# A change to a kernel

A Trainium2 kernel in raw Bass. Each change is traced through the code before it is run; then its result is given, and at the end why.

## The inputs

From the reference program:

~~~python
D_MODEL = 1024
BATCH = 1
SEQ = 1024
DEPTH = 1
MIX_WIDTH = D_MODEL
ATT_WIDTH = MIX_WIDTH // 2
RWKV_WIDTH = MIX_WIDTH - ATT_WIDTH
HD_ATT = 64
H_ATT = ATT_WIDTH // HD_ATT
HD_RWKV = 64
H_RWKV = RWKV_WIDTH // HD_RWKV
Q_LORA = 256
KV_LATENT = 128
IDX_HEADS = 8
IDX_DIM = 64
TOPK_MAX = 256
Q_BLOCK = 128
NUM_BUCKETS = 32
MAX_DISTANCE = 128
DECAY_LORA = 64
AAA_LORA = 64
GATE_LORA = 160
GN_EPS = 64e-5
ATT_COLS = Q_LORA + KV_LATENT + IDX_DIM + IDX_HEADS
RWKV_COLS = 3 * RWKV_WIDTH + DECAY_LORA + AAA_LORA + GATE_LORA
IN_COLS = ATT_COLS + RWKV_COLS
D_FF = -(-8 * D_MODEL // 768) * 256
NORM_EPS = 1e-6
CHUNK = 64
CONV_DIM = D_MODEL // 2
CONV_WIDTH = 3
N_HEADS = 8
NOPE_DIM = 64
ROPE_DIM = 32
V_DIM = 64
Q_LORA_2 = 384
KV_LORA = 256
ROPE_THETA = 10000.0
D_FF_2 = 2816
PLE_DIM = 256
EPS = 1e-6
QK_DIM = NOPE_DIM + ROPE_DIM
SPLIT_SIZES = (CONV_DIM, CONV_DIM, CONV_DIM, Q_LORA_2, KV_LORA, ROPE_DIM, D_MODEL, D_MODEL)
_drawn_inputs = setup_inputs
def setup_inputs(seed=0):
    out = dict(first_inputs(seed))
    for name, value in second_inputs(seed + 1).items():
        if name != "x":
            out[name + "_2"] = value
    return out
def setup_inputs(seed=0):
    import zlib
    import numpy as np
    out = dict(_drawn_inputs(seed))
    spreads = {}
    factors = {'ffn_post_norm': 2.845,
     'q_norm': 4.461,
     'kv_norm': 3.725,
     'idx_k_norm': 5.228,
     'w_decay_up': 8.0,
     'a0': 2.678,
     'k_k': 8.0,
     'ln_x_gain': 3.24,
     'ln_x_bias': 7.032,
     'g_q_lat_2': 8.0,
     'g_kv_lat_2': 8.0,
     'b_ffn_conv_2': 7.71}
    for name, (base, spread) in spreads.items():
        noise = np.random.default_rng([zlib.crc32(name.encode()), seed]).standard_normal(out[name].shape)
        drawn = base * np.exp(spread * noise) if base else spread * noise
        out[name] = __import__('jax').numpy.asarray(drawn.astype(out[name].dtype))
    for name, factor in factors.items():
        out[name] = (out[name] * factor).astype(out[name].dtype)
    return out
~~~

## The kernel

This version passes the check below. Parts that the changes do not touch are left out, as marked.

~~~python
import concourse.bass as bass
from concourse import mybir
import numpy as np
F = mybir.dt.float32
BF = mybir.dt.bfloat16
I32 = mybir.dt.int32
FR = mybir.dt.float32r
ALU = mybir.AluOpType
ACT = mybir.ActivationFunctionType
AX = mybir.AxisListType.X
MUL, ADD, SUB, MAX, POW = ALU.mult, ALU.add, ALU.subtract, ALU.max, ALU.pow
T, D, NT = 1024, 1024, 8
# ... lines 13 to 17 left out
FILL = -3.0e38
# ... lines 19 to 45 left out
    offs, at = {}, 0
# ... lines 47 to 52 left out
    hot = np.zeros((33, 1152), np.float32)
# ... lines 54 to 61 left out
    def up(self, event=None, by=1):
        self.n += by
        if event is not None:
            self.marks[event] = self.n
        return self.sem, by
    def mark(self, event):
        self.marks[event] = self.n
    def at(self, event):
        return self.sem, max(self.marks.get(event, 1), 1) if self.counting else self.marks[event]
    def own(self):
        return self.sem, max(self.n, 1)
    counting = True
class Blank:
    def wait_ge(self, *a, **k):
        return self
    then_inc = dma_start = matmul = transpose = tensor_copy = tensor_tensor = tensor_scalar = wait_ge
    scalar_tensor_tensor = tensor_tensor_reduce = tensor_reduce = activation = memset = wait_ge
    affine_select = reciprocal = tensor_tensor_scan = wait_ge
class Region:
    def __init__(self, nc, base, a, b):
        self.nc, self.base, self.at, self.end = nc, base, a, b
    def take(self, name, *shape, dt=F):
        n = int(np.prod(shape))
        self.at += -self.at % 8
        assert self.at + n <= self.end, (name, self.at, n, self.end)
        bytes_ = 2 if dt == BF else 4
        v = self.nc.alloc_sbuf_tensor_at(name, [128, n * 4 // bytes_], dt, offset=self.base + 4 * self.at).ap()
        self.at += n
        if len(shape) == 2:
            v = v.rearrange("p (a b) -> p a b", a=shape[0])
        if len(shape) == 3:
            v = v.rearrange("p (a b c) -> p a b c", a=shape[0], b=shape[1])
        return v
# ... lines 95 to 99 left out
    def put(self, key, i=None):
        i = self.count % self.n if i is None else i
        self.count += 1
        before = self.held.get(i)
# ... lines 104 to 109 left out
    def free(self, b):
        signal, event = self.until_[b]
        return signal.at(event)
    def until(self, b, signal, event):
        self.until_[b] = (signal, event)
def h8(ap):
    return ap.rearrange("p (h n) -> p h n", h=8)
def b8(ap, n=64):
    return ap.unsqueeze(2).to_broadcast([128, 8, n])
def flat4(ap):
    return ap.rearrange("p q n -> p (q n)")
def bcast(row, n):
    return row.to_broadcast([128, n])
NSLOT = 5
# ... lines 124 to 151 stand in the diff
class Plan:
    pass
def layout(nc, I, out):
    K = Plan()
    K.nc, K.I, K.out = nc, I, out
    table, hot, corner, offs = constants()
    K.offs = offs
    base = -(-nc.sbuf_base // 32) * 32
    TOTAL = 53200
    K.W1 = W1 = TOTAL
    K.W0 = W0 = NSLOT * SLOT + 2664
    K.M0 = M0 = W0 + 8192
    K.HI0 = HI0 = W0 + 16384
    K.region = region = lambda a, b: Region(nc, base, a, b)
    K.psum = nc.alloc_psum_tensor("psum", [128, 4096], F).ap()
    K.T, K.V, K.S, K.G = Signal(nc, "tensor_done"), Signal(nc, "vector_done"), Signal(nc, "scalar_done"), Signal(nc, "pool_done")
    K.D = {}
# ... lines 169 to 174 left out
    K.slots = [region(i * SLOT, (i + 1) * SLOT).take("slot", SLOT) for i in range(NSLOT)]
    K.raws = [region(i * 1024, (i + 1) * 1024).take("raw", 1024) for i in range(4)]
# ... lines 177 to 179 left out
    K.wpairs = [pair(HI0 + 8192 + i * 2048, "wcut", 1024) for i in range(3)]
    K.xpairs = [pair(HI0 + (22528, 14336, 15360, 16384)[i], "xcut", 512) for i in range(4)]
    gl = region(NSLOT * SLOT, W0)
    K.ident, K.cols, K.CF, K.nhalf, K.cst = [gl.take(n, w) for n, w in (
        ("ident", 128), ("cols", 112), ("CF", 176), ("nhalf", 64), ("cst", 16))]
    K.AB = gl.take("AB", 6, 8)
    K.st = gl.take("st", 64)
    K.GB, K.GB2 = gl.take("GB", 1024), gl.take("GBB", 1024)
    K.m8 = gl.take("m8", 8)
    K.C, at = {}, 0
    for n, w in VECTORS:
        K.C[n] = at
        at += w // 128
    K.table = lambda n: I["c_table"][:, offs[n][0]:offs[n][0] + offs[n][1]]
    K.x1d = nc.dram_tensor("x_one", [1024, 1024], F).ap()
    K.x2d = nc.dram_tensor("x_two", [1024, 1024], F).ap()
    K.pd = nc.dram_tensor("p_rows", [1025, 1536], F).ap()
    K.vbd = nc.dram_tensor("bias_rows", [8, 128, 1152], F)
    K.lat_d = nc.dram_tensor("latents", [128, 4096], F).ap()
    scr = region(W1 - 3440, W1)
    K.rows, K.rowsF = scr.take("rows", 128), scr.take("rowsF", 2, 128)
    K.cs, K.csz, K.th, K.sel = scr.take("cs", 8), scr.take("csz", 8, 32), scr.take("th", 8), scr.take("sel", 128)
    K.mrow = [scr.take("mrow", 256) for _ in range(2)]
    K.modc, K.nrow, K.relb = scr.take("modc", 48), scr.take("nrow", 2, 1024), scr.take("relb", 8)
    K.hT = region(W0, M0).take("hT", 8, 1024)
    r = region(M0, HI0)
    K.xt, K.sq = [r.take("xt", 1024) for _ in range(NT)], region(HI0, HI0 + 1024).take("sq", 1024)
    K.mixT = region(M0, HI0).take("mixT", 8, 1024)
    K.spill = region(M0, M0 + 4096).take("spill", 4096)
    def latents(a):
        return (a[:, 0:2048].rearrange("p (q n) -> p q n", q=2), a[:, 2048:3072].rearrange("p (q n) -> p q n", q=8), a[:, 3072:4096])
    K.cqT, K.ckv, K.ckvT = latents(K.spill)
    K.iqT = region(M0 + 4096, HI0).take("iqT", 4, 1024)
    r = region(HI0, W1 - 3440)
    K.scores, K.lora = r.take("scores", 4224), r.take("lora", 3, 1024)
    K.P3 = r.at
    K.stage = [r.take("stage", 8, 256) for _ in range(2)]
    K.rl = [r.take("rl", 1024) for _ in range(2)]
    K.ikT, K.att, K.iw = r.take("ikT", 1024), r.take("att", 8, 456), r.take("iw", 8, 8)
    K.kvB, K.ikB, K.zrow = r.take("kvB", 128), r.take("ikB", 64), r.take("zrow", 12)
    K.oh = r.take("oh", 1152)
    r = region(M0 + 4096, HI0)
    K.counts = [r.take("counted", 512, dt=BF) for _ in range(3)]
# ... lines 223 to 228 stand in the diff
    def five(reg, name, n):
# ... lines 230 to 232 left out
    K.MK, K.XX, K.TX, K.RR = five(lo, "MK", 2), five(lo, "XX", 2), heads(lo, "TX", 2), five(lo, "RR", 3)
    K.T1, later = heads(ph, "T1", 2), [ph.take("Pe", 512) for _ in range(2)]
    assert ph.at == K.P3 + 2048
    K.tmy, K.rowG, K.muV = ph.take("tmy", 512), ph.take("rowG", 2, 512), ph.take("muV", 512)
    assert ph.at == K.P3 + 4096
    K.wlo, K.wg0, K.wg1, K.mk = ph.take("wlo", 512), ph.take("wg", 512), ph.take("wg", 512), ph.take("mk", MASKS)
    K.muB, K.rowB, K.mx, K.prev = ph.take("muB", 1024), ph.take("rowB", 5, 512), ph.take("mx", 1024), ph.take("prev", 1024)
    K.sig, K.aa, K.Pi, K.kk, K.Pm, K.tmp = [ph.take(n, 512) for n in ("sig", "aa", "Pi", "kk", "Pm", "tmp")]
    K.Pes = [ph.take("Pe", 512)] + later
    K.PCs, K.sm, K.bon, K.H = ph.take("PC", 4, 8), ph.take("sm", 6, 8), ph.take("bon", 5, 8), ph.take("state", 4, 64)
    K.LV, K.rT = heads(spare, "LV", 2), [spare.take("rT", 4, 128) for _ in range(2)]
    assert spare.at == SLOT
    K.aT, K.bT, K.kT = [spare.take(n, 4, 128) for n in ("aT", "bT", "kT")]
    K.rT = [spare.take("rT", 4, 128)] + K.rT
    K.UT, K.Z = heads(spare, "UT", 2), heads(spare, "Z", 2)
    assert spare.at == 3 * SLOT
    K.SA = spare.take("SA", 2, 4, 64)
    K.Y, K.ysq, K.prevV = spare.take("Y", 512), spare.take("ysq", 512), spare.take("prevV", 512)
    K.gt = K.ysq
    K.vb, K.bt, K.kn = [[(mlow if i < (3, 3, 2)[k] else spare).take(n, 512) for i in range(4)] for k, n in enumerate(("vrow", "brow", "krow"))]
    mb = offs["cum"][0]
    K.mask = lambda n: K.mk[:, offs[n][0] - mb:offs[n][0] - mb + offs[n][1]]
    K.id64 = K.mask("id64")
    K.mk_src = I["c_table"][:, mb:mb + MASKS]
    r = region(W0, M0)
    K.back = r.take("spill", 4096)
    K.cqT2, K.ckv2, K.ckvT2 = latents(K.back)
    K.wuk, K.wuv = r.take("wuk", 8, 64), r.take("wuv", 8, 64)
    r, mid, last = region(HI0 + 4224, W1), region(2 * SLOT, 4 * SLOT), region(4 * SLOT, 5 * SLOT)
    K.qT1 = [r.take("qTa", 1024) for _ in range(2)]
    K.kT1 = [r.take("kTa", 1024)]
    assert r.at == K.P3
    K.Mh = [r.take("Mh", 1024) for _ in range(2)]
    K.Lg = [r.take("Lg", 1024) for _ in range(2)]
    K.idbf, K.s1 = r.take("idbf", 64, dt=BF), r.take("sa", 4, 8)
    K.Va, K.kT1 = r.take("Va", 8, 512), K.kT1 + [r.take("kTa", 1024)]
# ... lines 269 to 272 left out
    K.pT = [r.take("pT", 8, 128) for _ in range(2)] + [last.take("pT", 8, 128), e.take("pT", 8, 128)]
    K.kmem = lambda name, a, dt=F: region(a, a + 8192).take(name, 8, 1024, dt=dt)
    K.y = K.kmem("y", HI0)
    K.yw = K.kmem("yw", W0)
    K.hTa = K.kmem("hTa", HI0 + 14336)
    K.hi, K.lo = K.kmem("hT_hi", HI0, FR), K.kmem("hT_lo", HI0 + 14336, FR)
    K.f0 = region(W0, W0 + 16384).take("fS", 16, 1024)
    K.f1 = region(4096, 10240).take("fS", 6, 1024)
    K.xbufs = [[region(a + i * 1024, a + i * 1024 + 1024).take("xrow", 1024) for i in range(4)] for a in (4096, HI0 + 18432)]
    K.sqs = [region(a, a + 1024).take("sqq", 1024) for a in (8192, HI0 + 17408)]
    K.hT2 = K.kmem("hTb", W0 + 8192)
    K.hT4 = K.kmem("hTd", W0)
    H0 = W0 + 16384
    lo, r = region(W0, M0), region(H0, W1)
    K.obT, K.qlT, K.kpe = lo.take("obT", 4, 1024), lo.take("qlT", 3, 1024), lo.take("kpe", 8, 32)
    K.kvlT, K.trig = r.take("kvlT", 2, 1024), r.take("trig", 2, 128)
    P8 = r.at
    r = region(H0 + 8192, W1)
    K.lat, K.sq2 = r.take("lat", 8, 672), r.take("sqb", 8, 384)
    K.pos_i, K.pos_f, K.pos, K.invf = r.take("posi", 128), r.take("posf", 128), r.take("pos", 8), r.take("invf", 16)
    K.ang, K.nn, K.rr = r.take("ang", 128), r.take("nn", 128), r.take("rr", 128)
    assert r.at <= H0 + 17408
    K.wlat = [region(0, 3072).take("wlat", 8, 384), region(3072, 5376).take("wlat", 8, 288)]
    r = region(P8, W1)
    K.qkb, K.Vv = r.take("qkb", 8, 384), r.take("Vv", 8, 256)
    K.qT, K.kT2, K.crn = r.take("qT", 4, 1024), r.take("kTb", 4, 1024), r.take("crn", 1024)
    K.ro = region(r.at, W1).take("ro", 4, 512)
# ... lines 300 to 302 left out
    K.Lg2 = [c, last.take("Lgb", 1024), a, b, mid.take("Lgb", 1024), mid.take("Lgb", 1024)]
# ... lines 304 to 318 left out
def bank(K, b, n=1):
    return K.psum[:, b * 512:(b + n) * 512]
# ... lines 321 to 328 left out
def ring_tile(K, key, kt, cols):
    i = K.ring.slot[key]
    return K.slots[i][:, 0:kt * cols].rearrange("p (k c) -> p k c", k=kt), K.D[f"w{i}"]
# ... lines 332 to 341 left out
def proj_sync(sp, K):
# ... lines 343 to 358 left out
    sp.wait_ge(*V.at("relb"))
    sp.dma_start(K.relb[0:32, :], I["rel_bias"]).then_inc(*D["hot"].up(by=16))
# ... lines 361 to 367 stand in the diff
    return 1 if n < 16 else n % 2
def mod_rows(pe, K, key):
    n = MODS.index(key)
    b = mod_bank(n)
    w, landed = ring_tile(K, key, 8, 256)
    pe.wait_ge(*landed.at(key))
    pe.wait_ge(*K.bank.free(b))
    for i in range(2):
        for g in range(4):
            k = 2 * g + i
            mm = pe.matmul(bank(K, b)[32 * g:32 * g + 32, 0:256], K.csz[:, k, :], w[:, k, :], start=i == 0, stop=i == 1,
                           skip_group_check=True)
# ... lines 380 to 387 left out
def mod_sum(pe, K, key, b):
# ... lines 389 to 394 left out
    else:
        pe.wait_ge(*K.bank.free(0))
        for m in range(2):
            cc = key[1] * 8 + key[2] * 2 + m
            mm = pe.matmul(bank(K, 0)[:, cc:cc + 1], K.mrow[n % 2][:, m * 128:(m + 1) * 128], K.sel[:, 0:1], start=True, stop=True,
                           skip_group_check=True)
# ... lines 401 to 404 left out
def token_group(pe, K, b, w, n, t, first=False):
    p = bank(K, b)
    for k in range(8):
        if first:
            pe.wait_ge(*(K.S if k in SCALED_BY_ACT else K.V).at(("hT", k)))
        mm = pe.matmul(p[:, 0:n], K.hT[:, k, t * 128:(t + 1) * 128], w[:, k, 0:n], start=k == 0, stop=k == 7, skip_group_check=True)
    return mm
def proj_tensor(pe, K):
# ... lines 413 to 439 left out
    wb, lb = ring_tile(K, "att b", 8, 200)
    pe.wait_ge(*la.at("att a"))
    pe.wait_ge(*lb.at("att b"))
    for t in range(NT):
        for j, (w, n, E) in enumerate(((wa, 256, V), (wb, 200, S))):
            b = 2 + (2 * t + j) % 6
            pe.wait_ge(*B.free(b))
            token_group(pe, K, b, w, n, t, t == 0 and j == 0).then_inc(*T.up(("att", j, t)))
# ... lines 448 to 474 stand in the diff
            lora_tensor(pe, K, 0, n)
# ... lines 476 to 485 stand in the diff
def round_beside(i):
    n = i - BESIDE
    return (n - 3) // 2 if n >= 3 and n % 2 and i < len(ROW_STEPS) else None
LORA = ("lora a", 0, 128, 6), ("lora a", 128, 128, 2), ("lora b", 0, 32, 4)
def lora_tensor(pe, K, m, n):
    key, a, M, b = LORA[m]
    w, landed = ring_tile(K, key, 8, 256 if key == "lora a" else 32)
# ... lines 493 to 507 left out
def score_tensor(pe, K, t, q, n):
# ... lines 509 to 517 left out
    for o in range(0, W, 512):
        n = min(512, W - o)
        for j in range(2):
            r = slice(64 * j, 64 * j + 64)
            mm = pe.matmul(bank(K, bs[j], 2)[:, o:o + n], K.iqT[r, q, t * 128:(t + 1) * 128], K.ikT[r, o:o + n], start=True, stop=True,
                           skip_group_check=True)
            mm.then_inc(*T.up(("score", t, 2 * q + j)))
    for j in range(2):
        B.until(bs[j], S, ("score", t, 2 * q + j))
        if W > 512:
# ... lines 528 to 538 stand in the diff
        pe.transpose(p[:, 640:768], K.ikk[:, t, :], K.ident).then_inc(*T.up(step))
        B.until(b, V, step)
        B.until(b + 1, S, step)
    elif step[0] == "iq":
        q = step[1]
        w, landed = ring_tile(K, "idx q", 2, 512)
        if q == 0:
            pe.wait_ge(*landed.at("idx q"))
            pe.wait_ge(*V.at(("turn", 7)))
            pe.wait_ge(*S.at(("turn", 7)))
        for k in range(2):
            for half in range(2):
                h = slice(half * 512, (half + 1) * 512)
                mm = pe.matmul(p[:, h], w[:, k, q * 128:(q + 1) * 128], K.cqT[:, k, h], start=k == 0, stop=k == 1, skip_group_check=True)
        mm.then_inc(*T.up(step))
        if q == 3:
            T.mark(("free", "idx q"))
        E = S if q % 2 else V
        B.until(b, E, step)
        B.until(b + 1, E, step)
def row_tensor(pe, K, step, b):
    T, V, S, B = K.T, K.V, K.S, K.bank
    if step[0] == "rkv":
        _, c, t = step
        w, landed = ring_tile(K, ("rkv", c), 8, 256)
        pe.wait_ge(*landed.at(("rkv", c)))
        pe.wait_ge(*B.free(b))
        token_group(pe, K, b, w, 256, t).then_inc(*T.up(step))
        if t == 7:
            T.mark(("free", ("rkv", c)))
        B.until(b, S, step)
    else:
        mod_rows(pe, K, step)
def variance(v, K, dst, ss, n, eps):
    v.tensor_scalar(ss, ss, 1.0 / n, eps, MUL, ADD).then_inc(*K.V.up(dst))
def proj_vector(v, K):
# ... lines 575 to 619 left out
        v.tensor_scalar(K.hT[:, k, :], K.hT[:, k, :], K.AB[:, 0, k:k + 1], K.AB[:, 1, k:k + 1], MUL, ADD).then_inc(*V.up(("hT", k)))
# ... lines 621 to 647 stand in the diff
    K.best = best_rows(v, K)
    for m, steps in enumerate(LORA_PASSES):
# ... lines 650 to 664 stand in the diff
            v.scalar_tensor_tensor(K.AB[:, 2, :], K.modc[:, 32:40], 1.0, K.cols[:, K.C["ffn_pre"]:K.C["ffn_pre"] + 8], ADD, MUL).then_inc(*V.up())
# ... lines 666 to 671 stand in the diff
    L, mu = K.lora[0:M, m, :], K.cols[0:M, K.C["mu"] + m:K.C["mu"] + m + 1]
    v.wait_ge(*K.S.at(("lora", m)))
    v.wait_ge(*V.own())
    v.tensor_tensor(K.lprev[0:M, 1:1024], L[:, 0:1023], L[:, 1:1024], SUB).then_inc(*V.up())
    v.tensor_scalar(K.lprev[0:M, 0:1], L[:, 0:1], -1.0, None, MUL).then_inc(*V.up())
# ... lines 677 to 683 stand in the diff
def counted_by(K, t):
    return K.S if t >= 5 else K.V
def count_rows(v, K, n, candidates):
    V, S = K.V, K.S
    for t in TILES[::-1]:
# ... lines 689 to 712 left out
def best_rows(v, K):
    V, G = K.V, K.G
    count, sign, wanted, power_, part, cand, tmp, over = [K.top[:, i, :] for i in range(8)]
# ... lines 716 to 754 left out
    for i, t in enumerate(TILES):
# ... lines 756 to 767 left out
        v.scalar_tensor_tensor(tied, rank, float(TOP), tied, ALU.is_le, MUL).then_inc(*V.up())
        yield
        v.wait_ge(*V.own())
        v.scalar_tensor_tensor(K.maskb[:, MOFF[t]:MOFF[t] + W], above, -1.0, tied, ADD, ADD).then_inc(*V.up())
# ... lines 772 to 777 stand in the diff
        v.wait_ge(*T.at(step))
        v.tensor_scalar(K.cqT[:, 0, ts_], p[:, 0:128], col(K, "q_norm", 0), None, MUL).then_inc(*V.up())
        v.tensor_scalar(K.cqT[:, 1, ts_], p[:, 128:256], col(K, "q_norm", 1), None, MUL).then_inc(*V.up(step))
    elif step[0] == "iq":
        if step[1] % 2 == 0:
            v.wait_ge(*T.at(step))
            v.tensor_copy(K.iqT[:, step[1], :], p).then_inc(*V.up(step))
# ... lines 785 to 793 left out
def mod_vector(v, K, step, b):
    T, V, D = K.T, K.V, K.D
    if step[1] in (2, 5):
        gi = 0 if step[1] == 2 else 1
        dst = (K.GB, K.GB2)[gi][:, step[2] * 256:(step[2] + 1) * 256]
# ... lines 799 to 806 left out
def proj_scalar(s, K):
# ... lines 808 to 828 left out
    for k in SCALED_BY_ACT:
        s.activation(K.hT[:, k, :], K.hT[:, k, :], ACT.Identity, scale=K.AB[:, 0, k:k + 1],
                     bias=K.AB[:, 1, k:k + 1]).then_inc(*S.up(("hT", k)))
    for g, (j, nm) in enumerate(((2, "mix_post_norm"), (5, "ffn_post_norm"))):
        s.dma_start((K.GB, K.GB2)[g], bcast(I["ada_b"][0:1, j * 1024:(j + 1) * 1024], 1024)).then_inc(*D["gb"].up(by=16))
        s.dma_start(K.nrow[:, g, :], bcast(I[nm][0:1, :], 1024)).then_inc(*D["gb"].up("gb", 16))
    s.dma_start(K.kvB, bcast(I["kv_norm"][0:1, :], 128)).then_inc(*D["m2"].up(by=16))
    s.dma_start(K.ikB, bcast(I["idx_k_norm"][0:1, :], 64)).then_inc(*D["m2"].up("m2", 16))
# ... lines 837 to 855 stand in the diff
        if n == 16:
            lora_scalar(s, K, 0)
    K.sums = best_sums(s, K)
    for m, steps in enumerate(LORA_PASSES):
        if m:
            lora_scalar(s, K, m)
# ... lines 862 to 874 stand in the diff
    s.activation(K.lora[0:M, m, :], bank(K, b, 2)[0:M, :], ACT.Copy).then_inc(*K.S.up(("lora", m)))
def low_scalar(s, K, m):
    L = K.lora[0:(64, 128, 32)[m], m, :]
    s.wait_ge(*K.V.at(("shift", m)))
# ... lines 879 to 884 stand in the diff
        s.wait_ge(*T.at(step))
        s.activation(K.ckvT[:, ts_], p[:, 512:640], ACT.Copy).then_inc(*S.up())
        s.activation(K.ikT[:, ts_], p[:, 640:768], ACT.Copy).then_inc(*S.up(step))
    elif step[0] == "iq":
        if step[1] % 2:
            s.wait_ge(*T.at(step))
            s.activation(K.iqT[:, step[1], :], p, ACT.Copy).then_inc(*S.up(step))
# ... lines 892 to 898 left out
def row_scalar(s, K, step, b):
    if step[0] == "mod":
        return mod_rows_scalar(s, K, step)
    _, c, t = step
    i = 1 - c % 2
    if c >= 2:
        s.wait_ge(*K.D[f"st{i}"].at(c - 2))
    s.wait_ge(*K.T.at(step))
    s.activation(K.stage[i][:, t, :], bank(K, b)[:, 0:256], ACT.Copy).then_inc(*K.S.up(step))
def power(g, K, event, until, dst, src):
    g.wait_ge(*K.V.at(until))
    g.tensor_tensor(dst, src, K.nhalf[:, 0:src.shape[1]], POW).then_inc(*K.G.up(event))
def proj_pool(g, K):
# ... lines 912 to 915 left out
    g.wait_ge(*G.own())
# ... lines 917 to 933 stand in the diff
            g.dma_start(K.pd[1 + a * 128:1 + (a + 4) * 128, 1280:1536].rearrange("(t p) c -> p t c", p=128),
                        K.stage[0][:, a:a + 4, :]).then_inc(*D["st2" if a else "st0"].up((5, a // 4), 16))
        elif step[0] == "rkv" and step[2] == 7:
            c = step[1]
            g.wait_ge(*S.at(("rkv", c, 7)))
            g.dma_start(K.pd[1:1025, c * 256:(c + 1) * 256].rearrange("(t p) c -> p t c", p=128),
# ... lines 940 to 945 stand in the diff
BLOCKS = (2, 4, 8, 16, 32)
# ... lines 947 to 969 stand in the diff
def wide_row(K, name):
    row = K.I[name][0:1].rearrange("o h n -> o (h n)") if name == "r_k" else K.I[name][0:1, :]
    return bcast(row, 512)
def rwkv_rows(sp, K):
    I, D = K.I, K.D
# ... lines 975 to 980 stand in the diff
    sp.wait_ge(*D["st0"].at((5, 0)))
    sp.wait_ge(*D["spill"].at("out"))
    values_load(sp, K, 0)
    sp.wait_ge(*D["late"].at("mu"))
    for i, nme in enumerate(("ln_x_gain", "ln_x_bias")):
# ... lines 986 to 1121 left out
def free_pool(g, K, t, j):
    T, V, G = K.T, K.V, K.G
    s = t % 2
    MT, XT = K.MK[s][:, :, 0, :, :], K.XX[s][:, :, 1, :, :]
    four = lambda a: a.unsqueeze(1).unsqueeze(1).to_broadcast([128, 2, 4, 64])
    if j == 0:
        g.wait_ge(*V.at(("MK", t)))
        g.tensor_tensor(XT, MT, four(K.mask("u1")), MUL).then_inc(*G.up())
        g.wait_ge(*G.own())
        g.tensor_tensor(XT, XT, four(K.id64), ADD).then_inc(*G.up(("XT0", t)))
        if t == 0:
            g.wait_ge(*K.D["st2"].at((5, 1)))
        g.tensor_tensor(K.T1[s], MT, four(K.mask("u2")), MUL).then_inc(*G.up(("T1", t, 2)))
    if j in (3, 5, 7, 9):
        n = BLOCKS[(j - 3) // 2]
        g.wait_ge(*T.at(("TX", t, n)))
        g.tensor_tensor(K.T1[s], MT, four(K.mask(f"u{2 * n}")), MUL).then_inc(*G.up(("T1", t, 2 * n)))
# ... lines 1139 to 1266 left out
def front_tensor(pe, K, t, j):
# ... lines 1268 to 1282 left out
    if j == 3:
        pe.wait_ge(*B.free(7))
        for q in range(4):
            mm = pe.matmul(p[:, q * 2:q * 2 + 2], K.sig[:, q * 128:(q + 1) * 128], K.mask("tot"), start=True, stop=True,
                           skip_group_check=True)
        mm.then_inc(*T.up(("tot", t)))
        B.until(7, S, ("PC", t))
    if j in (5, 6):
        src = ((K.Pes[t % 3], V, "a"), (K.Pm, V, "r"), (K.kn[t % 4], V, "k"), (K.bt[t % 4], G, "b"))
        for i in range(2 * j - 10, 2 * j - 8):
            x_, E, n = src[i]
# ... lines 1294 to 1299 left out
def front_vector(v, K, t, j):
    T, V, S, G, D = K.T, K.V, K.S, K.G, K.D
    sig, aa, kk, tmp, Pe, Pm, Pi, sm, rowB, mx, kn = K.sig, K.aa, K.kk, K.tmp, K.Pes[t % 3], K.Pm, K.Pi, K.sm, K.rowB, K.mx, K.kn[t % 4]
    r_, k_ = mx[:, 0:512], mx[:, 512:1024]
    if j in (0, 1):
        if t:
            if j == 0:
                v.wait_ge(*T.at(("tot", t - 1)))
            else:
                v.wait_ge(*G.at(("brow", t - 1)))
        else:
            v.wait_ge(*D["rb"].at("rb"))
        v.wait_ge(*T.at(("low", t, j)))
        v.tensor_tensor((sig, aa)[j], bank(K, 7), rowB[:, (W0_ROW, A0_ROW)[j], :], ADD).then_inc(*V.up(("low", t, j)))
    if j == 2:
        v.wait_ge(*S.at(("Pi", t)))
# ... lines 1316 to 1318 left out
        v.wait_ge(*G.at(("mixed", t)))
        v.tensor_tensor(mx, mx, K.prev, ADD).then_inc(*V.up(("mx", t)))
    if j == 3:
        v.wait_ge(*V.at(("mx", t)))
# ... lines 1323 to 1350 left out
def front_scalar(s, K, t, j):
    T, V, S, G = K.T, K.V, K.S, K.G
    p = bank(K, 7)
    if j == 0:
        s.wait_ge(*V.at(("low", t, 0)))
        s.activation(K.sig, K.sig, ACT.Tanh, scale=0.5).then_inc(*S.up(("low", t, 0)))
    if j == 1:
        s.wait_ge(*V.at(("low", t, 1)))
        s.activation(K.aa, K.aa, ACT.Tanh, scale=0.5).then_inc(*S.up(("low", t, 1)))
        s.wait_ge(*S.own())
        s.activation(K.aa, K.aa, ACT.Identity, scale=0.5, bias=K.cst[:, 0:1]).then_inc(*S.up(("aa", t)))
    if j == 2:
        if t == 0:
            s.wait_ge(*K.D["mk"].at("mk"))
        s.wait_ge(*T.at(("cum", t)))
        if t:
            s.wait_ge(*T.at(("turned", t - 1, 1)))
            s.wait_ge(*V.at(("krow", t - 1)))
            s.wait_ge(*G.at(("brow", t - 1)))
        s.activation(K.Pm, p, ACT.Exp, bias=K.mask("shift")[:, 0:1]).then_inc(*S.up())
        s.activation(K.Pi, p, ACT.Exp, scale=-1.0, bias=K.mask("shift")[:, 1:2]).then_inc(*S.up(("Pi", t)))
    if j == 3:
        s.wait_ge(*V.at(("Pe", t)))
        s.activation(K.Pes[t % 3], K.Pes[t % 3], ACT.Exp, bias=K.mask("shift")[:, 2:3]).then_inc(*S.up(("Pe", t)))
        s.wait_ge(*T.at(("tot", t)))
        s.activation(K.PCs[:, t % 4, :], p[:, 0:8], ACT.Exp, bias=K.mask("shift")[:, 3:4]).then_inc(*S.up(("PC", t)))
        if t:
            s.wait_ge(*V.at(("bonus", t - 1)))
        s.wait_ge(*V.at(("kk", t)))
        s.activation(K.tmp, K.kk, ACT.Square).then_inc(*S.up(("kk", t)))
    if j in (5, 6):
        for i in range(2 * j - 10, 2 * j - 8):
            dst = (K.aT, K.rT[t % 3], K.kT, K.bT)[i]
            if t:
# ... lines 1385 to 1400 stand in the diff
            g.wait_ge(*D["late"].at("mu"))
        g.tensor_tensor(K.prevV, K.prevV, vt, SUB).then_inc(*G.up())
        g.wait_ge(*G.own())
# ... lines 1404 to 1409 stand in the diff
        g.wait_ge(*V.at(("kn", t)))
        g.tensor_tensor(K.tmp, mx[:, 0:512], K.kn[t % 4], MUL).then_inc(*G.up(("rk", t)))
        g.wait_ge(*G.own())
        g.tensor_tensor(K.tmp, K.tmp, K.rowB[:, RK_ROW, :], MUL).then_inc(*G.up(("rkk", t)))
    if j == 4:
        g.wait_ge(*V.at(("unit", t)))
        if t == 0:
            g.wait_ge(*D["spill"].at("out"))
# ... lines 1418 to 1421 left out
FREE, STATE = 7, 21
# ... lines 1423 to 1447 left out
def rwkv_scalar(s, K):
    for g, tiles in rounds_of():
# ... lines 1450 to 1456 left out
        if g < BEST_ROUNDS:
            for _ in range(best_steps(g)):
                next(K.sums, None)
# ... lines 1460 to 1462 left out
def rwkv_pool(g, K):
    for _, tiles in rounds_of():
        for t, r in tiles:
# ... lines 1466 to 1474 stand in the diff
ATT = [(q, t) for q in range(4) for t in ORDER]
def distances_load(sp, K, h):
    sp.dma_start(K.Mh[h % 4], bass.AP(K.vbd, h * 128 * 1152 + 127, [[1151, 128], [1, 1024]])).then_inc(*K.D[f"toep{h % 4}"].up(h, 16))
# ... lines 1478 to 1490 left out
def query_tensor(pe, K, q, j, b):
# ... lines 1492 to 1498 left out
    else:
        mm = pe.matmul(bank(K, b), K.wuk[:, 2 * q:2 * q + 2, :].rearrange("p a b -> p (a b)"), K.ckvT2[:, hs], start=True, stop=True,
                       skip_group_check=True)
# ... lines 1502 to 1690 left out
def stream_load(sp, K, name, n):
    src, kt, cols = K.streams[name][n]
    N = K.stream_at[name] + n
# ... lines 1694 to 1716 left out
def cut_to(v, K, name, n, last=None):
    N = K.stream_at[name] + n
# ... lines 1719 to 1888 left out
def post_square(s, K, P, t):
    S = K.S
    for h in range(2):
        E = K.row_out[P.rows][P.part][h]
# ... lines 1893 to 1996 left out
    def at(part):
        def hook(eng, K, g, f):
            if g == g0:
                part(eng, K, K.posts[name], t0, f)
        return hook
# ... lines 2002 to 2035 left out
def ffn_tensor(pe, K):
    ffn_start_tensor(pe, K, "ffn", K.posts["p1"])
    for n in range(2 * NM):
# ... lines 2039 to 2041 left out
        E = K.V if n % 2 else K.S
# ... lines 2043 to 2859 left out
~~~

## The check

Each version is built for the chip and then run in the instruction-level simulator with its race detector on. The run must end, and the outputs must be finite and agree with the reference within bounds. A version can fail by a data race, a semaphore race, a deadlock, NaN or inf, wrong values, a read of memory that it has not written, or a refusal by the build. The simulator fills memory that was never written with NaN and refuses most reads of bytes that still belong to an earlier tile. The race detector takes semaphore waits and drains, with what follows from them, as order. Queue order serves between TensorE's matmuls and transposes, except in the row-tile case below; on another engine it does not order a compute instruction's write after an earlier compute instruction's read, whatever the distance. It also counts as data races, when nothing orders them, two engines on one PSUM bank and 32-partition quadrant, reads included; two matmuls from different row tiles of one tiling mode into one bank and quadrant; and two Pool instructions in which different Q7 cores both read or both write the same 16 partitions, the cores being counted from each operand's start partition. A wait on an engine's compute instruction covers its earlier compute instructions. Most reads of SBUF or PSUM bytes last written under another tensor's name are refused, padding included.

## Change 1, to the kernel above

~~~diff
--- before.py
+++ after.py
@@ -124,28 +124,33 @@
 VECTORS = [("c", 1024), ("ada_b", 6144), ("mix_pre", 1024), ("ffn_pre", 1024), ("mix2", 1024), ("ffn2", 1024),
            ("q_norm", 256), ("kv_norm", 128), ("q_lat", 384), ("kv_lat", 256), ("mu", 256), ("mu2", 128),
            ("conv_a", 1536)]
-ROW_LOADS = [("mod", j, q) for j in (0, 1) for q in range(4)] + ["att a", "att b", ("rkv", 0), "idx q", ("rkv", 1), "lora a", "lora b",
+ROW_LOADS = [("mod", j, q) for j in (0, 1) for q in range(4)] + ["att a", "att b", ("rkv", 0), "idx q", "lora a", "lora b", ("rkv", 1),
              ("rkv", 2)]
-LAT_STEPS = [("turn", t) for t in range(NT)] + [("iq", q) for q in range(4)]
+LAT_STEPS = [("rkv", 0, t) for t in range(5)] + [("turn", 0), ("turn", 1), ("rkv", 0, 5), ("turn", 2), ("turn", 3), ("rkv", 0, 6),
+             ("turn", 4), ("turn", 5), ("rkv", 0, 7), ("turn", 6), ("turn", 7)] + [("iq", q) for q in range(4)]
+LAT_BANK, _n = [], [0, 0]
+for _s in LAT_STEPS:
+    _row = _s[0] == "rkv"
+    LAT_BANK.append((6, 7, 0, 1)[_n[1] % 4] if _row else 2 + 2 * (_n[0] % 2))
+    _n[_row] += 1
 SCORES = [(t, q) for t in range(NT - 1, 1, -1) for q in range(4)]
 _mods = [("mod", j, q) for j in (3, 4, 2, 5) for q in range(4)]
 ROW_STEPS, _chunk_done = [], []
 for _c in range(1, 6):
     for _t in range(NT):
         ROW_STEPS.append(("rkv", _c, _t))
-        if (1, 5) <= (_c, _t) < (3, 5):
+        if _c < 4 and (8 * _c - 8 + _t) % 3:
             ROW_STEPS.append(_mods[sum(s[0] == "mod" for s in ROW_STEPS)])
     _chunk_done.append(sum(s[0] == "mod" for s in ROW_STEPS))
 assert [s for s in ROW_STEPS if s[0] == "mod"] == _mods
 for _i, _s in enumerate(_mods):
     ROW_LOADS.append(_s)
     ROW_LOADS += [("rkv", _c + 3) for _c in range(3) if min(_chunk_done[_c] + 2, len(_mods)) == _i + 1]
-SLOT_OF = {_s: (1, 3, 4)[_i % 3] for _i, _s in enumerate(_mods)}
-SLOT_OF.update({("rkv", _c): 2 * (_c % 2) for _c in range(2, 6)})
+SLOT_OF = {_s: 1 + _i % 3 for _i, _s in enumerate(_mods)}
+SLOT_OF.update({("rkv", _c): 4 * (_c % 2) for _c in range(1, 6)})
 MODS = [s for s in ROW_LOADS if s[0] == "mod"]
-ROWS_FIRST = len(LAT_STEPS) // 2
 BESIDE = len(ROW_STEPS) - 2 * NT
-ROW_BANK = [6 + i % 2 if i < ROWS_FIRST else 2 + i % 6 if i < BESIDE else 2 + i % 5 for i in range(len(ROW_STEPS))]
+ROW_BANK = [2 + i % 6 if i < BESIDE else 2 + i % 5 for i in range(len(ROW_STEPS))]
 MOFF = {}
 for _t in range(2, NT):
     MOFF[_t] = sum((u + 1) * 128 for u in range(2, _t))
@@ -223,6 +228,7 @@
     K.over, K.tied, K.rank = r.take("over", 512, dt=BF), r.take("tied", 512, dt=BF), r.take("rank", 1024)
     K.maskb = region(HI0, HI0 + 2112).take("maskb", 2112, dt=BF)
     K.top = region(W1 - 48, W1).take("top", 8, 6)
+    K.sqs3 = [region(a, a + 4 * n).take("squares", 4, n) for a, n in ((K.P3, 256), (K.P3 + 1024, 128), (K.P3 + 1536, 64))]
     K.lprev, K.ikk = K.rl[0], K.rl[1].rearrange("p (t n) -> p t n", t=8)
     lo, ph, spare, mlow = region(W0, M0), region(K.P3, W1 - 48), region(0, NSLOT * SLOT), region(M0, M0 + 4096)
     MASKS = offs["inv"][0] - offs["cum"][0]
@@ -361,7 +367,9 @@
     sp.dma_start(K.oh[0:33, :], I["c_hot"]).then_inc(*D["hot"].up("hot", 16))
     for key in ROW_LOADS:
         ring_load(sp, K, key, *row_weight(K, key))
-        if key == ("rkv", 4):
+        if key == ("rkv", 2):
+            latents_store(sp, K)
+        if key == MODS[10]:
             rwkv_weights(sp, K)
     rwkv_rows(sp, K)
 def mod_bank(n):
@@ -448,27 +456,8 @@
             B.until(b, E, ("att", j, t))
     T.mark(("free", "att a"))
     T.mark(("free", "att b"))
-    w, landed = ring_tile(K, ("rkv", 0), 8, 256)
-    pe.wait_ge(*landed.at(("rkv", 0)))
-    for t in range(NT):
-        b = 2 + (4 + t) % 6
-        pe.wait_ge(*B.free(b))
-        token_group(pe, K, b, w, 256, t).then_inc(*T.up(("rkv", 0, t)))
-        B.until(b, S, ("rkv", 0, t))
-    T.mark(("free", ("rkv", 0)))
-    pe.wait_ge(*D["hot"].at("hot"))
-    for i, o in enumerate(range(0, 1152, 512)):
-        n = min(512, 1152 - o)
-        pe.wait_ge(*B.free(2 + i))
-        mm = pe.matmul(bank(K, 2 + i)[0:8, 0:n], K.relb[0:33, :], K.oh[0:33, o:o + n], start=True, stop=True, skip_group_check=True)
-        B.until(2 + i, S, ("bias", i))
-    mm.then_inc(*T.up("bias"))
-    pe.wait_ge(*V.at("latents"))
-    pe.wait_ge(*V.at("modulation 0"))
-    for i, step in enumerate(LAT_STEPS):
-        lat_tensor(pe, K, step, 2 + 2 * (i % 2))
-        if i % 2:
-            row_tensor(pe, K, ROW_STEPS[i // 2], ROW_BANK[i // 2])
+    for step, b in zip(LAT_STEPS, LAT_BANK):
+        lat_tensor(pe, K, step, b)
     for n, (t, q) in enumerate(SCORES):
         score_tensor(pe, K, t, q, n)
         if n < 16:
@@ -476,10 +465,17 @@
     for m in (1, 2):
         for n in range(16):
             lora_tensor(pe, K, m, n)
-    for i in range(ROWS_FIRST, len(ROW_STEPS) + 1):
+    pe.wait_ge(*D["hot"].at("hot"))
+    for i, o in enumerate(range(0, 1152, 512)):
+        n = min(512, 1152 - o)
+        pe.wait_ge(*B.free(2 * i))
+        mm = pe.matmul(bank(K, 2 * i)[0:8, 0:n], K.relb[0:33, :], K.oh[0:33, o:o + n], start=True, stop=True, skip_group_check=True)
+        B.until(2 * i, S, ("bias", i))
+    mm.then_inc(*T.up("bias"))
+    for i in range(len(ROW_STEPS) + 1):
         if i < len(ROW_STEPS):
             row_tensor(pe, K, ROW_STEPS[i], ROW_BANK[i])
-        if ROW_STEPS[i - 1][0] == "mod":
+        if i and ROW_STEPS[i - 1][0] == "mod":
             mod_sum(pe, K, ROW_STEPS[i - 1], ROW_BANK[i - 1])
         if round_beside(i) is not None:
             front_tensor(pe, K, 0, round_beside(i))
@@ -528,11 +524,15 @@
             B.until(bs[j] + 1, S, ("score", t, 2 * q + j))
 def lat_tensor(pe, K, step, b):
     T, V, S, B = K.T, K.V, K.S, K.bank
+    if step[0] == "rkv":
+        return row_tensor(pe, K, step, b)
     p = bank(K, b, 2)
     pe.wait_ge(*B.free(b))
     pe.wait_ge(*B.free(b + 1))
     if step[0] == "turn":
         t = step[1]
+        if t == 0:
+            pe.wait_ge(*V.at("latents"))
         pe.transpose(p[:, 0:128], K.att[:, t, 0:128], K.ident)
         pe.transpose(p[:, 128:256], K.att[:, t, 128:256], K.ident)
         pe.transpose(p[:, 512:640], K.ckv[:, t, :], K.ident)
@@ -621,27 +621,13 @@
     for t in range(NT):
         v.wait_ge(*T.at(("att", 0, t)))
         v.tensor_copy(K.att[:, t, 0:256], bank(K, 2 + 2 * t % 6)[:, 0:256]).then_inc(*V.up(("att", 0, t)))
-    v.wait_ge(*S.at(("att", 1, 7)))
-    sq = K.stage[0]
-    for j, (a, n, dst) in enumerate(((0, 256, K.att[:, :, 0:256]), (256, 128, K.ckv), (384, 64, K.ikk[:, :, 0:64]))):
-        x_ = K.att[:, :, a:a + n]
-        v.wait_ge(*V.own())
-        v.tensor_tensor(sq[:, :, 0:n], x_, x_, MUL).then_inc(*V.up())
-        v.wait_ge(*V.own())
-        v.tensor_reduce(K.st[:, 0:8], sq[:, :, 0:n], AX, ADD).then_inc(*V.up())
-        v.wait_ge(*V.own())
-        variance(v, K, ("lv", j), K.st[:, 0:8], n, 1e-6)
-        v.wait_ge(*G.at(("lr", j)))
-        v.tensor_tensor(dst, x_, b8(K.st[:, 16:24], n), MUL).then_inc(*V.up())
-    v.wait_ge(*V.own())
-    v.wait_ge(*D["m2"].at("m2"))
-    v.tensor_tensor(K.ckv, K.ckv, K.kvB.unsqueeze(1).to_broadcast([128, 8, 128]), MUL).then_inc(*V.up())
-    v.tensor_tensor(K.ikk[:, :, 0:64], K.ikk[:, :, 0:64], K.ikB.unsqueeze(1).to_broadcast([128, 8, 64]), MUL).then_inc(*V.up())
-    v.wait_ge(*V.own())
-    v.tensor_copy(K.ikk[:, :, 64:128], K.ikk[:, :, 0:64]).then_inc(*V.up())
-    v.tensor_scalar(K.iw, K.att[:, :, 448:456], float(8 ** -0.5 * 64 ** -0.5), None, MUL).then_inc(*V.up("latents"))
-    for i, step in enumerate(LAT_STEPS):
-        lat_vector(v, K, step, 2 + 2 * (i % 2))
+        if 4 <= t < 7:
+            norms_vector(v, K, 0, t - 4)
+    for part in range(3):
+        norms_vector(v, K, 1, part)
+    V.mark("latents")
+    for step, b in zip(LAT_STEPS, LAT_BANK):
+        lat_vector(v, K, step, b)
     for t, q in SCORES:
         score_vector(v, K, t, 2 * q)
         score_vector(v, K, t, 2 * q + 1)
@@ -650,15 +636,15 @@
         shift_vector(v, K, m)
         for _ in range(steps):
             next(K.best)
-    for i in range(ROWS_FIRST, len(ROW_STEPS) + 1):
-        if i == ROWS_FIRST + 4:
+    for i in range(len(ROW_STEPS) + 1):
+        if i == 4:
             for m in (1, 2):
                 L = K.lora[0:(128, 128, 32)[m], m, :]
                 v.wait_ge(*S.at(("gate tanh", m)))
                 v.tensor_scalar(L, L, 0.5, 0.5, MUL, ADD).then_inc(*V.up())
         for _ in range(passes_beside(i)):
-            next(K.best)
-        if ROW_STEPS[i - 1][0] == "mod":
+            next(K.best, None)
+        if i and ROW_STEPS[i - 1][0] == "mod":
             mod_vector(v, K, ROW_STEPS[i - 1], ROW_BANK[i - 1])
         if i == BESIDE:
             v.wait_ge(*V.at("modulation 1"))
@@ -666,6 +652,36 @@
             v.tensor_copy(K.AB[:, 3, :], K.modc[:, 24:32]).then_inc(*V.up())
         if round_beside(i) is not None:
             front_vector(v, K, 0, round_beside(i))
+LATENTS = (0, 256), (256, 128), (384, 64)
+def norms_vector(v, K, hf, part):
+    V = K.V
+    ts_ = slice(4 * hf, 4 * hf + 4)
+    if part == 0:
+        v.wait_ge(*K.S.at(("att", 1, 4 * hf + 3)))
+        v.wait_ge(*V.own())
+        for j, (a, n) in enumerate(LATENTS):
+            x_, sq = K.att[:, ts_, a:a + n], K.sqs3[j]
+            v.tensor_tensor(sq, x_, x_, MUL).then_inc(*V.up())
+            v.wait_ge(*V.own())
+            v.tensor_reduce(K.st[:, 4 * j:4 * j + 4], sq, AX, ADD).then_inc(*V.up())
+        v.wait_ge(*V.own())
+        for j, (a, n) in enumerate(LATENTS):
+            variance(v, K, ("lv", hf), K.st[:, 4 * j:4 * j + 4], n, 1e-6)
+    if part == 1:
+        v.wait_ge(*K.G.at(("lr", hf)))
+        for j, dst in enumerate((K.att[:, ts_, 0:256], K.ckv[:, ts_, :], K.ikk[:, ts_, 0:64])):
+            a, n = LATENTS[j]
+            v.tensor_tensor(dst, K.att[:, ts_, a:a + n], K.st[:, 16 + 4 * j:20 + 4 * j].unsqueeze(2).to_broadcast([128, 4, n]), MUL).then_inc(
+                *V.up(("latents divided", hf)))
+    if part == 2:
+        v.wait_ge(*V.own())
+        v.wait_ge(*K.D["m2"].at("m2"))
+        v.tensor_tensor(K.ckv[:, ts_, :], K.ckv[:, ts_, :], K.kvB.unsqueeze(1).to_broadcast([128, 4, 128]), MUL).then_inc(*V.up())
+        ikk = K.ikk[:, ts_, 0:64]
+        v.tensor_tensor(ikk, ikk, K.ikB.unsqueeze(1).to_broadcast([128, 4, 64]), MUL).then_inc(*V.up())
+        v.wait_ge(*V.own())
+        v.tensor_copy(K.ikk[:, ts_, 64:128], ikk).then_inc(*V.up())
+        v.tensor_scalar(K.iw[:, ts_, :], K.att[:, ts_, 448:456], float(8 ** -0.5 * 64 ** -0.5), None, MUL).then_inc(*V.up())
 LORA_PASSES = 14, 16, 0
 def shift_vector(v, K, m):
     V, M = K.V, (128, 128, 32)[m]
@@ -677,7 +693,7 @@
     v.wait_ge(*V.own())
     v.scalar_tensor_tensor(L, K.lprev[0:M, :], mu, L, MUL, ADD).then_inc(*V.up(("shift", m)))
 def passes_beside(i):
-    return 4 if ROW_STEPS[i - 1][0] == "rkv" and i <= BESIDE else 2
+    return 4 if i and ROW_STEPS[i - 1][0] == "rkv" and round_beside(i) is None else 2
 TILES = list(range(2, NT))
 def score_tile(K, t):
     return K.scores[:, MOFF[t]:MOFF[t] + (t + 1) * 128]
@@ -772,6 +788,8 @@
         yield
 def lat_vector(v, K, step, b):
     T, V, S = K.T, K.V, K.S
+    if step[0] == "rkv":
+        return
     p = bank(K, b, 2)
     if step[0] == "turn":
         ts_ = slice(step[1] * 128, (step[1] + 1) * 128)
@@ -837,19 +855,8 @@
     for t in range(NT):
         s.wait_ge(*T.at(("att", 1, t)))
         s.activation(K.att[:, t, 256:456], bank(K, 2 + (2 * t + 1) % 6)[:, 0:200], ACT.Copy).then_inc(*S.up(("att", 1, t)))
-    for t in range(NT):
-        s.wait_ge(*T.at(("rkv", 0, t)))
-        s.activation(K.stage[1][:, t, :], bank(K, 2 + (4 + t) % 6)[:, 0:256], ACT.Copy).then_inc(*S.up(("rkv", 0, t)))
-    s.wait_ge(*T.at("bias"))
-    for i, o in enumerate(range(0, 1152, 512)):
-        n = min(512, 1152 - o)
-        s.activation(K.oh[0:8, o:o + n], bank(K, 2 + i)[0:8, 0:n], ACT.Copy).then_inc(*S.up(("bias", i)))
-    s.wait_ge(*S.own())
-    s.dma_start(K.vbd.ap(), K.oh[0:8, :].unsqueeze(1).to_broadcast([8, 128, 1152])).then_inc(*D["bias"].up("bias", 16))
-    for i, step in enumerate(LAT_STEPS):
-        lat_scalar(s, K, step, 2 + 2 * (i % 2))
-        if i % 2:
-            row_scalar(s, K, ROW_STEPS[i // 2], ROW_BANK[i // 2])
+    for step, b in zip(LAT_STEPS, LAT_BANK):
+        lat_scalar(s, K, step, b)
     for n, (t, q) in enumerate(SCORES):
         for j in range(2):
             score_scalar(s, K, t, 2 * q + j, score_bank(n, j), 2 * n + j)
@@ -862,13 +869,22 @@
         low_scalar(s, K, m)
         for _ in range(steps):
             next(K.sums, None)
-    for i in range(ROWS_FIRST, len(ROW_STEPS) + 1):
+    s.wait_ge(*T.at("bias"))
+    for i, o in enumerate(range(0, 1152, 512)):
+        n = min(512, 1152 - o)
+        s.activation(K.oh[0:8, o:o + n], bank(K, 2 * i)[0:8, 0:n], ACT.Copy).then_inc(*S.up(("bias", i)))
+    s.wait_ge(*S.own())
+    s.dma_start(K.vbd.ap(), K.oh[0:8, :].unsqueeze(1).to_broadcast([8, 128, 1152])).then_inc(*D["bias"].up("bias", 16))
+    for i in range(len(ROW_STEPS) + 1):
+        j = round_beside(i)
         if i < len(ROW_STEPS):
             row_scalar(s, K, ROW_STEPS[i], ROW_BANK[i])
+        if j is not None and j >= 5:
+            front_scalar(s, K, 0, j)
         for _ in range(passes_beside(i)):
             next(K.sums, None)
-        if round_beside(i) is not None:
-            front_scalar(s, K, 0, round_beside(i))
+        if j is not None and j < 5:
+            front_scalar(s, K, 0, j)
 def lora_scalar(s, K, m):
     M, b = LORA[m][2:]
     s.wait_ge(*K.T.at(("lora", m)))
@@ -879,6 +895,8 @@
     s.activation(L, L, ACT.Tanh, scale=0.5 if m else 1.0).then_inc(*K.S.up(("gate tanh", m)))
 def lat_scalar(s, K, step, b):
     T, V, S = K.T, K.V, K.S
+    if step[0] == "rkv":
+        return row_scalar(s, K, step, b)
     p = bank(K, b, 2)
     if step[0] == "turn":
         ts_ = slice(step[1] * 128, (step[1] + 1) * 128)
@@ -917,17 +935,18 @@
     g.dma_start(K.pd[0].rearrange("(a b) -> a b", a=128), K.zrow).then_inc(*D["prows"].up("zero row", 16))
     for t in range(NT):
         power(g, K, ("xr", t), ("xv", t), K.st[:, 16 + t:17 + t], K.st[:, t:t + 1])
-    for j in range(3):
-        power(g, K, ("lr", j), ("lv", j), K.st[:, 16:24], K.st[:, 0:8])
+    for hf in range(2):
+        if hf:
+            g.wait_ge(*V.at(("latents divided", 0)))
+        power(g, K, ("lr", hf), ("lv", hf), K.st[:, 16:28], K.st[:, 0:12])
     g.wait_ge(*S.at(("rkv", 0, 7)))
     g.dma_start(K.pd[1:1025, 0:256].rearrange("(t p) c -> p t c", p=128), K.stage[1]).then_inc(*D["st1"].up(0, 16))
+    for t in TILES[::-1]:
+        a = K.scores[:, MOFF[t] + t * 128:MOFF[t] + (t + 1) * 128]
+        g.wait_ge(*V.at(("score", t, 7)))
+        g.affine_select(out=a, in_=a, compare_op=ALU.is_ge, fill=FILL, base=0, pattern=[[-1, 128]],
+                        channel_multiplier=1).then_inc(*G.up(("masked", t)))
     for i, step in enumerate(ROW_STEPS):
-        if i == ROWS_FIRST:
-            for t in TILES[::-1]:
-                a = K.scores[:, MOFF[t] + t * 128:MOFF[t] + (t + 1) * 128]
-                g.wait_ge(*V.at(("score", t, 7)))
-                g.affine_select(out=a, in_=a, compare_op=ALU.is_ge, fill=FILL, base=0, pattern=[[-1, 128]],
-                                channel_multiplier=1).then_inc(*G.up(("masked", t)))
         if step in (("rkv", 5, 3), ("rkv", 5, 7)):
             a = step[2] - 3
             g.wait_ge(*S.at(step))
@@ -940,6 +959,8 @@
                         K.stage[1 - c % 2]).then_inc(*D[f"st{1 - c % 2}"].up(c, 16))
         if round_beside(i) is not None:
             front_pool(g, K, 0, round_beside(i))
+            if round_beside(i) == 5:
+                keys_pool(g, K, 1)
 def fence(eng, K, stage):
     for X in (K.T, K.V, K.S, K.G):
         eng.wait_ge(*X.at(("end", stage)))
@@ -947,23 +968,23 @@
 STEP, LAST = 7, 33
 BEST_ROUNDS = 30
 def best_steps(g):
-    return 3 if g < 14 else 2
+    return 2
 def rounds_of():
     for g in range(STEP, STEP * (NT - 1) + LAST):
         yield g, [(t, g - STEP * t) for t in range(NT) if 0 <= g - STEP * t < LAST]
 W0_ROW, A0_ROW, KK_ROW, KA_ROW, RK_ROW = range(5)
+def latents_store(sp, K):
+    sp.wait_ge(*K.V.at(("turn", 7)))
+    sp.wait_ge(*K.S.at(("turn", 7)))
+    sp.dma_start(K.lat_d, K.spill).then_inc(*K.D["spill"].up("out", 16))
 def rwkv_weights(sp, K):
     I, D, V, S = K.I, K.D, K.V, K.S
-    sp.wait_ge(*V.at(("turn", 7)))
-    sp.wait_ge(*S.at(("turn", 7)))
-    sp.dma_start(K.lat_d, K.spill).then_inc(*D["spill"].up("out", 16))
     sp.wait_ge(*V.at(("shift", 2)))
     sp.dma_start(K.wlo[0:64, :], I["w_decay_up"][0]).then_inc(*D["mk"].up(by=16))
     sp.dma_start(K.wlo[64:128, :], I["w_aaa_up"][0]).then_inc(*D["mk"].up(by=16))
     sp.dma_start(K.wg0, I["w_gate_up"][0, 0:128, :]).then_inc(*D["mk"].up(by=16))
     sp.dma_start(K.wg1[0:32, :], I["w_gate_up"][0, 128:160, :]).then_inc(*D["mk"].up(by=16))
     sp.dma_start(K.mk, K.mk_src).then_inc(*D["mk"].up("mk", 16))
-    sp.wait_ge(*D["bias"].at("bias"))
     for i, nme in enumerate(("w0", "a0", "k_k", "k_a", "r_k")):
         sp.dma_start(K.rowB[:, i, :], wide_row(K, nme)).then_inc(*D["rb"].up("rb", 16))
     sp.dma_start(K.muB, bcast(I["mu_shift"][0:1, 0:1024], 1024)).then_inc(*D["mu"].up("mu", 16))
@@ -975,6 +996,7 @@
     sp.wait_ge(*D["st0"].at(3))
     sp.wait_ge(*D["st1"].at(2))
     sp.wait_ge(*D["prows"].at("zero row"))
+    sp.wait_ge(*D["bias"].at("bias"))
     keys_load(sp, K, 0)
     sp.wait_ge(*D["st1"].at(4))
     sp.dma_start(K.muV, bcast(I["mu_shift"][0:1, 1024:1536], 512)).then_inc(*D["late"].up("mu", 16))
@@ -1385,16 +1407,19 @@
                 s.wait_ge(*T.at(("RR", t - 1)))
             s.wait_ge(*T.at(("turned", t, i)))
             s.activation(flat4(dst), p, ACT.Copy).then_inc(*S.up(("turned", t, i)))
-VALUES, VALUES_FIRST = 6, 8
+VALUES, VALUES_FIRST = 6, 7
+def keys_pool(g, K, t):
+    G = K.G
+    g.wait_ge(*K.D["raw"].at(t))
+    g.tensor_tensor(K.prev, K.prev, K.mx, SUB).then_inc(*G.up())
+    g.wait_ge(*G.own())
+    g.tensor_tensor(K.prev, K.prev, K.muB, MUL).then_inc(*G.up(("mixed", t)))
 def front_pool(g, K, t, j):
     T, V, S, G, D = K.T, K.V, K.S, K.G, K.D
     prev, mx, vt = K.prev, K.mx, K.vb[t % 4]
-    if j == 0:
+    if t == 0 and j == 0:
         g.wait_ge(*D["mu"].at("mu"))
-        g.wait_ge(*D["raw"].at(t))
-        g.tensor_tensor(prev, prev, mx, SUB).then_inc(*G.up())
-        g.wait_ge(*G.own())
-        g.tensor_tensor(prev, prev, K.muB, MUL).then_inc(*G.up(("mixed", t)))
+        keys_pool(g, K, 0)
     if j == (VALUES if t else VALUES_FIRST):
         g.wait_ge(*D["prev"].at(t))
         if t == 0:
@@ -1404,6 +1429,8 @@
         g.tensor_tensor(K.prevV, K.prevV, K.muV, MUL).then_inc(*G.up())
         g.wait_ge(*G.own())
         g.tensor_tensor(vt, vt, K.prevV, ADD).then_inc(*G.up(("vrow", t)))
+    if t and j == VALUES and t + 1 < NT:
+        keys_pool(g, K, t + 1)
     if j == 3:
         g.wait_ge(*V.at(("kk2", t)))
         g.tensor_tensor(K.sm[:, 1, :], K.sm[:, 0, :], K.cst[:, 0:8], POW).then_inc(*G.up(("norm", t)))
@@ -1466,9 +1493,9 @@
             if r >= STATE:
                 state_pool(g, K, t, r - STATE)
             elif r >= FREE:
-                free_pool(g, K, t, r - FREE)
                 if t == 0 and r == VALUES_FIRST:
                     front_pool(g, K, t, r)
+                free_pool(g, K, t, r - FREE)
             else:
                 front_pool(g, K, t, r)
 ORDER = (4, 3, 5, 2, 6, 1, 7, 0)
~~~

### Trace

1. Hunks in order.
 - Constants: `ROW_LOADS`, `LAT_STEPS`, the new `LAT_BANK`, `ROW_STEPS`, `SLOT_OF`, `ROW_BANK`.
 - `K.sqs3` at `K.P3`.
 - sp: `latents_store` after `("rkv", 2)`; `rwkv_weights` after `MODS[10]`.
 - TensorE: rkv 0 rows among the turns, the bias matmuls after lora in banks 0, 2, 4, all row steps afterwards.
 - VectorE: `norms_vector` in halves, `st[:, 0:12]` and `16:28`; `passes_beside`.
 - ScalarE: the bias copy and the `vbd` store moved after lora; `front_scalar` j >= 5 ahead of the sums.
 - Pool: two `lr` powers, masks earlier, `keys_pool` a tile early, `VALUES_FIRST` 7.
 - `D["bias"]`: the wait moves from before the `rowB` loads to before `keys_load(sp, K, 0)`.

2. Schedule. Indices 0 to 23 of chunks 1 to 3 that are not multiples of 3 number 16, so all 16 mods are placed and the assert holds. There are 56 steps and BESIDE = 40. Steps 40 to 47 are rkv 4 and 48 to 55 rkv 5. Rounds 0 to 6 fall at i = 43, 45, ..., 55. `_chunk_done` begins 5, 10, 16, so rkv 3, 4, 5 load after mods number 7, 12, 16. `MODS[10]` is the third late mod.

3. Can the ring deadlock? Counted slots give att a 3, att b 4, rkv 0 0, idx q 1, lora a 2, lora b 3. Then rkv 1 takes 4, rkv 2 takes 0, and mods cycle 1, 2, 3. The rkv 3 load needs rkv 1 finished, which needs mods 0 to 4, and seven are loaded by then. rkv 4 needs rkv 2 finished, which needs ten mods, and twelve are loaded. rkv 5 needs rkv 3 finished, with all sixteen loaded. `rwkv_weights` waits for `("shift", 2)`, which needs lora b, already loaded. No cycle appears in the printed waits.

4. Does rkv 5 in slot 4 collide with front buffers? `LV` plus two `rT` is 2048 words, so SLOT = 2048. Slot 1 holds `aT`, `bT`, `kT`, `rT[0]`; slot 2 `UT`, `Z`; slot 3 `SA`, `Y`, `ysq`, `prevV`. Slot 4 holds `vb[3]`, `bt[3]`, `kn[2]`, `kn[3]`, wanted only from tile 2. The mod slots 1 to 3 are finished by i = 41. This closes.

5. Banks. The rkv 0 rows use 6, 7, 0, 1 twice; turns use pairs 2-3 and 4-5. Both kinds wait on `K.bank.free`. The dropped wait on `"modulation 0"` is a question for bank 0. The first token group waits on every `("hT", k)`, whose scaling uses `AB`, built from that modulation, so its read comes earlier. Bias banks also wait on `B.free(2 * i)` and register `("bias", i)`.

6. Norms. `sqs3` takes 1024, 512 and 256 words inside `stage[0]`. rkv 0 goes to `stage[1]`; `stage[0]` is next written by rkv 1, behind `"latents"`. Each square is written in full and read after `V.own()`. For half 0, Pool waits on the last `("lv", 0)`, then writes `st[:, 16:28]`. For half 1 it waits on `("latents divided", 0)`, marked by the last of three divisions. VectorE rewrites `st[:, 0:12]` only after `("lr", 0)`. `nhalf` is 64 wide and 12 are taken. This closes.

7. Pass counts. The old ROW loop made 140 calls, with 30 in lora and 3*14 + 2*16 = 74 later: 244. The new loop makes 2 + 24*4 + 16*2 + 9*4 + 7*2 = 180, with 30 and 60: 270. The generators end no later in total, and `next(K.best, None)` tolerates an early end.

8. Pool early keys. At i = 53 Pool waits for `raw` of tile 1. `values_load` for tile 0 needs `st0` `(5, 0)`, issued at i = 51, so that wait is met. The body of the later `keys_load` calls is left out. ScalarE j = 5 before its sums needs transposes whose sources are produced in left-out lines; no cycle can be shown.

9. The moved bias wait: what did it guard? Counting from `K.P3`: two `stage` 4096, two `rl` 6144, `ikT` 7168, `att` 10816, `iw` 10880, `kvB` 11008, `ikB` 11072, `zrow` 11084, aligned to 11088. So `oh` is 11088 to 12240. The `vbd` store reads `oh[0:8]` and now starts after lora.

10. In the rwkv layout, with M = MASKS: `mk` begins at 4096 + 1536 = 5632. `muB` ends at 6656 + M, `rowB` at 9216 + M, `mx` at 10240 + M, `prev` at 11264 + M; `sig` is 11264 + M to 11776 + M and `aa` to 12288 + M. `ph` ends at W1 - 48. W0 = 12904, HI0 = 29288, P3 = 36584, so 16568 words are available. The remaining takes sum to 15224 + M, so M <= 1344. `rowB` therefore ends by 10560, clear of `oh`, and loading it without the bias wait is safe. `prev` overlaps `oh` for small M and is covered by the new wait before `keys_load`.

11. Is `sig` covered? At i = 43 VectorE runs `v.wait_ge(*D["rb"].at("rb"))`, `v.wait_ge(*T.at(("low", t, j)))`, then writes `sig`. Formerly `rb` loads were issued after `sp.wait_ge(*D["bias"].at("bias"))`, so the `rb` wait implied that the store had read `oh`. Now they are issued without it. The low products use `lora`, `wlo` and the `mk` loads, none behind bias. The `mixed` event, which does lie behind `keys_load(0)`, is first waited on by VectorE at j = 2, after both `sig` and `aa`. ScalarE only issued the store. The Trainium skill states that only a DMA's full completion count shows that it has finished, so issue order gives nothing.

12. Do the bytes meet? `sig` meets `oh` when 11264 + M < 12240, that is M < 976. The table is left out. The masks visible are `cum` 128, `tot` 2, `shift` at least 4, `id64` 64, and `u1` to `u32`, 6*64 = 384: about 582. A few more 64-wide masks for `MK` and `RR` would bring it to some 700 to 850, under 976. The exact width is not printed, so the overlap is probable, not certain. The front TensorE lines at j = 0 are also partly left out.

13. Pool order at r = 7. Values for tile 0 now come before `free_pool`, behind `prev` and `late` waits; `T1` still follows `("st2", (5, 1))`. The store of `(5, 7)` is issued at i = 55, earlier. This closes.

14. Weighing. Ring, banks, norms and pass counts close. The remaining exposed place is the `vbd` store's read of `oh` against VectorE's first writes of `sig` and perhaps `aa`, once ordered through `rb` and no longer so by any printed wait. It depends on a mask width that the visible names put below the threshold. The forecast is a data race there, with a real chance of passing if the masks are wider.

Verdict before the run: it fails with a data race (chance of passing: 42 in 100).

### Result

The version failed with a data race.

~~~text
RaceCondition: Single-core race (core 0)
READ(relb_92) without proper synchronization with prior op WRITE(top_126) which is DVE instruction #180, but this READ is only synchronized with DVE instructions through #151.
Prior Instruction I-20365 : DVE TensorScalarPtr out=[dt.bfloat16@over_122_set:[[1024, 128], [1, 640]], dt.float32@top_126_set+2:[[48, 128], [1, 1]]] in=[dt.float32@scores_106_set+896:[[4224, 128], [1, 640]], 0.000000000000000000000000000000000000011754943508222875, 0] op0=AluOpType.is_ge reverse0=False op1=AluOpType.add reverse1=False apply_transpose=False is_tensor_scalar_addr=False is_scalar_tensor_tensor=False is_tensor_tensor_scan=False negate_second_output=False  update:S[vector_done]++1
Current Instruction I-1995 :  PE Matmult wait:S[scalar_done]>=109 out=[dt.float32@psum_set:[[4096, 8], [1, 512]]] in=[dt.float32@oh_118_set:[[1152, 33], [1, 512]], dt.float32@relb_92_set:[[8, 33], [1, 8]]] start_tensor_calc=True stop_tensor_calc=True tile_size=(64, 32) tile_position=(0, 0) 
~~~

## Why change 1 failed

Another version passed the same check. Against the failing version:

~~~diff
--- before.py
+++ after.py
@@ -201,7 +201,7 @@
     K.pd = nc.dram_tensor("p_rows", [1025, 1536], F).ap()
     K.vbd = nc.dram_tensor("bias_rows", [8, 128, 1152], F)
     K.lat_d = nc.dram_tensor("latents", [128, 4096], F).ap()
-    scr = region(W1 - 3440, W1)
+    scr = region(W1 - 3488, W1)
     K.rows, K.rowsF = scr.take("rows", 128), scr.take("rowsF", 2, 128)
     K.cs, K.csz, K.th, K.sel = scr.take("cs", 8), scr.take("csz", 8, 32), scr.take("th", 8), scr.take("sel", 128)
     K.mrow = [scr.take("mrow", 256) for _ in range(2)]
@@ -215,7 +215,7 @@
         return (a[:, 0:2048].rearrange("p (q n) -> p q n", q=2), a[:, 2048:3072].rearrange("p (q n) -> p q n", q=8), a[:, 3072:4096])
     K.cqT, K.ckv, K.ckvT = latents(K.spill)
     K.iqT = region(M0 + 4096, HI0).take("iqT", 4, 1024)
-    r = region(HI0, W1 - 3440)
+    r = region(HI0, W1 - 3488)
     K.scores, K.lora = r.take("scores", 4224), r.take("lora", 3, 1024)
     K.P3 = r.at
     K.stage = [r.take("stage", 8, 256) for _ in range(2)]
@@ -1331,6 +1331,7 @@
                 v.wait_ge(*G.at(("brow", t - 1)))
         else:
             v.wait_ge(*D["rb"].at("rb"))
+            v.wait_ge(*D["bias"].at("bias"))
         v.wait_ge(*T.at(("low", t, j)))
         v.tensor_tensor((sig, aa)[j], bank(K, 7), rowB[:, (W0_ROW, A0_ROW)[j], :], ADD).then_inc(*V.up(("low", t, j)))
     if j == 2:
~~~

`scr = region(W1 - 3440, W1)` takes 128 + 256 + 8 + 256 + 8 + 128 + 512 + 48 + 2048 = 3392 words before `relb`, so `relb` is words W1 - 48 to W1 - 40. `K.top = region(W1 - 48, W1)` begins on the same word: `relb` shares the six counts and the first two words of the next row of `top`.

Before the change the bias matmul read `relb` ahead of the scores and of `best_rows`. Change 1 puts it after the lora loops, while VectorE runs 14 + 16 calls of `next(K.best)`. I-20365, DVE #180, writes `top` word 2 (640 columns from scores+896, so t = 4). I-1995 reads `relb` as its stationary operand, ordered only through DVE #151.

Deciding rule, from the check and the message: a read on another engine needs a semaphore path from the earlier write to the same bytes. The overlap comes from the code.

`W1 - 3488` moves `relb` to W1 - 96 to W1 - 88, clear of `top`; the matching limit on `r` keeps that area disjoint, and `oh` still ends at 48824. This cures the overlap; a wait by TensorE for that count would only have ordered the damage. A chip could be harmed: any count written before the matmul reads replaces bias weights.

The trace in hindsight. Reached the outcome by a wrong cause. Steps 9 to 12 chose the `vbd` store's read of `oh` against `sig`; the message names `relb` and `top`. Step 5 looked at the moved matmul's banks, not at who else owns its operand.

Step 7: "3*14 + 2*16 = 74 later: 244" is false. `rounds_of` starts at g = 7, so 3*7 + 2*16 = 53 and 223 in all. The new "30 and 60: 270" is 30 and 46: 256. Its conclusion survives.

Step 3: "which needs mods 0 to 4" counts one too many, since mod 4 comes after `("rkv", 1, 7)`; mods 0 to 3 suffice and the margin only grows. Step 10: "for small M" understates the overlap of `prev`, words 10240 + M to 11264 + M, with `oh`; they meet for every M up to 1344. The wait before `keys_load` covers it all the same.

Step 14: "The remaining exposed place" is false; `relb` was another.

The `sig` fault was not run. It rests on a left-out mask width and stays likely; the passing version adds the `bias` wait before `sig`. Steps 8 and 12 also leaned on left-out lines.

To carry over. When a read is moved later, add up the word range of each operand and look for every other name placed on that range, then ask whether the new place still precedes that name's first write.
